# A change to a kernel

A Trainium2 kernel in Tile. Each change is traced through the code before it is run; then its result is given, and at the end why.

## The inputs

From the reference program:

~~~python
D_MODEL = 1024
BATCH = 1
SEQ = 1024
DEPTH = 1
DEC_BATCH = 1
DEC_SEQ = 64
PAST_LEN = 1024
CHUNK = 64
N_PREV_CHUNKS = 8
BAND_PAST = N_PREV_CHUNKS * CHUNK
BAND = BAND_PAST + CHUNK
HEAD_DIM = 64
H_A = 8
H_B = 8
WIDTH_A = H_A * HEAD_DIM
WIDTH_B = H_B * HEAD_DIM
MIX_WIDTH = WIDTH_A + WIDTH_B
IN_COLS = 3 * WIDTH_A + 3 * WIDTH_B + H_B
REL_CLIP = 128
Q_BLOCK = 128
N_MEM = 256
H_M = 4
HEAD_DIM_M = D_MODEL // H_M
D_FF = 2816
CONV_W = 3
EPS = 1e-6
kernel_name = "hybrid_chunk_band_fox_stream_step"
_drawn_inputs = setup_inputs
def setup_inputs(seed: int = 0) -> dict:
    key = jax.random.key(seed)
    ks = jax.random.split(key, 32)
    f32 = jnp.float32
    L = DEPTH
    la = min(BAND_PAST, PAST_LEN)
    def nrm(k, shape, scale=1.0):
        return jax.random.normal(k, shape, f32) * scale
    def gain(k, shape):
        return 1.0 + 0.1 * nrm(k, shape)
    return {
        'x_prompt': nrm(ks[0], (BATCH, SEQ, D_MODEL)),
        'x_sample': nrm(ks[1], (DEC_BATCH, DEC_SEQ, D_MODEL)),
        'cache_a_k': nrm(ks[2], (L, DEC_BATCH, la, H_A, HEAD_DIM)),
        'cache_a_v': nrm(ks[3], (L, DEC_BATCH, la, H_A, HEAD_DIM)),
        'cache_b_k': nrm(ks[4], (L, DEC_BATCH, PAST_LEN, H_B, HEAD_DIM)),
        'cache_b_v': nrm(ks[5], (L, DEC_BATCH, PAST_LEN, H_B, HEAD_DIM)),
        'cache_b_logf': jax.nn.log_sigmoid(3.0 + nrm(ks[6], (L, DEC_BATCH, PAST_LEN, H_B))),
        'cache_mem_k': nrm(ks[7], (L, DEC_BATCH, N_MEM, H_M, HEAD_DIM_M)),
        'cache_mem_v': nrm(ks[8], (L, DEC_BATCH, N_MEM, H_M, HEAD_DIM_M)),
        'state_conv': nrm(ks[9], (L, DEC_BATCH, CONV_W - 1, D_FF)),
        'mem_prompt': nrm(ks[10], (BATCH, N_MEM, D_MODEL)),
        'w_in': nrm(ks[11], (L, D_MODEL, IN_COLS), D_MODEL ** -0.5),
        'b_f': 3.0 + 0.1 * nrm(ks[12], (L, H_B)),
        'g_qa': gain(ks[13], (L, HEAD_DIM)),
        'g_ka': gain(ks[14], (L, HEAD_DIM)),
        'rel_bias': nrm(ks[15], (L, H_A, 2 * REL_CLIP + 1), 0.1),
        'g_qb': gain(ks[16], (L, HEAD_DIM)),
        'g_kb': gain(ks[17], (L, HEAD_DIM)),
        'w_o': nrm(ks[18], (L, MIX_WIDTH, D_MODEL), MIX_WIDTH ** -0.5),
        'g_norm1': gain(ks[19], (L, D_MODEL)),
        'g_norm2': gain(ks[20], (L, D_MODEL)),
        'g_mem': gain(ks[21], (L, D_MODEL)),
        'w_mq': nrm(ks[22], (L, D_MODEL, D_MODEL), D_MODEL ** -0.5),
        'w_mkv': nrm(ks[23], (L, D_MODEL, 2 * D_MODEL), D_MODEL ** -0.5),
        'g_mq': gain(ks[24], (L, HEAD_DIM_M)),
        'g_mk': gain(ks[25], (L, HEAD_DIM_M)),
        'w_mo': nrm(ks[26], (L, D_MODEL, D_MODEL), D_MODEL ** -0.5),
        'g_norm3': gain(ks[27], (L, D_MODEL)),
        'w_up': nrm(ks[28], (L, D_MODEL, 2 * D_FF), D_MODEL ** -0.5),
        'w_conv': nrm(ks[29], (L, CONV_W, D_FF), CONV_W ** -0.5),
        'b_conv': nrm(ks[30], (L, D_FF), 0.02),
        'w_down': nrm(ks[31], (L, D_FF, D_MODEL), D_FF ** -0.5),
    }
def setup_inputs(seed=0):
    import zlib
    import numpy as np
    out = dict(_drawn_inputs(seed))
    spreads = {}
    factors = {'cache_b_logf': 2.864,
     'g_qa': 7.228,
     'rel_bias': 8.0,
     'g_norm2': 4.99,
     'g_mq': 4.36,
     'b_conv': 5.477}
    for name, (base, spread) in spreads.items():
        noise = np.random.default_rng([zlib.crc32(name.encode()), seed]).standard_normal(out[name].shape)
        drawn = base * np.exp(spread * noise) if base else spread * noise
        out[name] = __import__('jax').numpy.asarray(drawn.astype(out[name].dtype))
    for name, factor in factors.items():
        out[name] = (out[name] * factor).astype(out[name].dtype)
    return out
~~~

## The kernel

This version passes the check below. Parts that the changes do not touch are left out, as marked.

~~~python
from contextlib import ExitStack
import concourse.bass as bass
import concourse.tile as tile
from concourse import mybir
from concourse._compat import with_exitstack
F32 = mybir.dt.float32
F32R = mybir.dt.float32r
ACT = mybir.ActivationFunctionType
ALU = mybir.AluOpType
AX = mybir.AxisListType
PSUM = bass.MemoryType.PSUM
DRAM = bass.MemoryType.DRAM
P = 128
T = 1024
S = 64
N = T + S
D = 1024
KT = 8
# ... lines 19 to 22 left out
SLOW = 7
LEFT = (4, 5, 6, 8)
PER = (4, 6, 7, 8, 6, 5, 6, 0, 0)
STAGE = 10
WARM = 20
EPS = 1e-6
# ... lines 29 to 32 left out
H, Q = N // 2, N // 4
ROWS = (0, 4, 1, 5, 2, 6, 3, 7)
NG = NF // 2
@with_exitstack
def hybrid_step(ctx: ExitStack, tc: tile.TileContext, i: dict, o: dict):
    nc = tc.nc
    act, dve, pool, pe = nc.scalar, nc.vector, nc.gpsimd, nc.tensor
    def f32(ap):
        return ap.bitcast(F32)
    act.preload_act_table_set("natural_log_exp_and_others")
    const = ctx.enter_context(tc.tile_pool(name="const", bufs=1, side="left"))
    dram = ctx.enter_context(tc.tile_pool(name="dram", bufs=1, space=DRAM))
# ... lines 45 to 48 left out
    gcol = const.tile([P, 4, KT], F32, name="gcol")
    mhalf = const.tile([P, 4], F32, name="mhalf")
    dve.memset(mhalf, -0.5)
    gk = const.tile([P, 2, 64], F32, name="gk")
    gd = const.tile([P, 2, 2], F32, name="gd")
    bfb = const.tile([P, 8], F32, name="bfb")
# ... lines 55 to 61 stand in the diff
        y = pl.tile([rows, n], F32, name="rsq_y", bufs=3)
        a = pl.tile([rows, n], F32, name="rsq_a", bufs=3)
        act.activation(y, ms, ACT.Ln)
        act.activation(y, y, ACT.Exp, scale=-0.5)
        dve.tensor_tensor(a, ms, y, op=ALU.mult)
        dve.scalar_tensor_tensor(a, a, -0.5, y, op0=ALU.mult, op1=ALU.mult)
        dve.scalar_tensor_tensor(out, a, 1.5, y, op0=ALU.add, op1=ALU.mult)
    small = ctx.enter_context(tc.tile_pool(name="small", bufs=1, side="left"))
    rstd1 = small.tile([P, 9], F32, name="rstd1")
    eps1 = small.tile([P, 9], F32, name="eps1")
    ssq = small.tile([P, 9], F32, name="ssq")
    flog = small.tile([P, 9, 8], F32, name="flog")
    ctok = small.tile([P, NT, 8], F32, name="ctok")
    stok = small.tile([P, 4], F32, name="stok")
# ... lines 76 to 81 stand in the diff
    wk = right.enter_context(tc.tile_pool(name="wk", bufs=1, side="right"))
    heads = ExitStack()
    wa = heads.enter_context(tc.tile_pool(name="wa", bufs=1, side="right"))
    def bank(tag):
        return ps.tile([P, 512], F32, name=tag, bufs=1 if tag in ("tq", "O") else 2)
    left = ExitStack()
    xp = left.enter_context(tc.tile_pool(name="xp", bufs=1, side="left"))
    weights = ExitStack()
    wp = weights.enter_context(tc.tile_pool(name="wp", bufs=1, side="left"))
# ... lines 91 to 93 left out
    def x_part(a, k, t0, n):
        return x2[a, t0 // 256][k // 4][:, k % 4, t0 % 256:t0 % 256 + n]
    xs = xp.tile([P, KT, 2, S], F32R, name="xs")
    def load_w(p, k):
        nw = 392 if p == 0 else 384
        raw = wp.tile([P, 392], F32, name="wraw", bufs=4)
        nc.sync.dma_start(raw[:, :nw], i["w0"][k] if p == 0 else i["w1"][p - 1, k])
        return raw
    def split_w(p, k, raw):
        nw = 392 if p == 0 else 384
        hi = wp.tile([P, 392], F32R, name="whi", bufs=12)
        lo = wp.tile([P, 392], F32R, name="wlo", bufs=12)
        act.copy(hi[:, :nw], raw[:, :nw])
# ... lines 107 to 117 stand in the diff
            xn = wk.tile([P, N], F32, name="s", bufs=4)
            nc.sync.dma_start(xn[:, :D], i["mem"][t * P:(t + 1) * P])
            act.activation(xn[:, :D], xn[:, :D], ACT.Square, scale=1.0 / 32, accum_out=msum[:, t:t + 1])
        dve.tensor_scalar(msum, msum, EPS, None, op0=ALU.add)
        rsq(wk, msum, rmem, 2)
        dve.tensor_scalar(emem, msum, EPS, None, op0=ALU.mult)
    xns = {}
    def load_stats(t):
        rows = P if t < NT else S
        xn = xns[t] = wk.tile([P, N], F32, name="s", bufs=4)
        nc.sync.dma_start(xn[:rows, :D], i["xn"][t * P:t * P + rows])
    def stats(t):
        rows = P if t < NT else S
        if t not in xns:
            load_stats(t)
        xn = xns.pop(t)
        act.activation(xn[:rows, :D], xn[:rows, :D], ACT.Square, scale=1.0 / 32, accum_out=ssq[:rows, t:t + 1])
    def stats_end(t0, t1):
        ms = wk.tile([P, 9], F32, name="ms1", bufs=2)
        n = t1 - t0
        dve.tensor_scalar(ms[:, :n], ssq[:, t0:t1], EPS, None, op0=ALU.add)
# ... lines 139 to 208 stand in the diff
        dve.tensor_reduce(m[:rows], sq[:rows].rearrange("p (h d) -> p h d", h=4), axis=AX.X, op=ALU.add)
        qk = wa.tile([P, 4, 2, 64], F32, name="qk", bufs=2)
        if kind == 0:
            pool.tensor_scalar(m[:rows], m[:rows], eps_ap, 1.0, op0=ALU.add, op1=ALU.mult)
            pool.tensor_tensor(r[:rows], m[:rows], mhalf[:rows, 0:4], op=ALU.pow)
            pool.tensor_tensor(qk[:rows], raw[:rows, :256].rearrange("p (h o d) -> p h o d", h=4, o=1).broadcast_to([rows, 4, 2, 64]),
                               r[:rows].rearrange("p (h o d) -> p h o d", o=1, d=1).broadcast_to([rows, 4, 2, 64]), op=ALU.mult)
        else:
            dve.tensor_scalar(m[:rows], m[:rows], eps_ap, None, op0=ALU.add)
            pool.tensor_tensor(r[:rows], m[:rows], mhalf[:rows, 0:4], op=ALU.pow)
            for h in range(4):
# ... lines 220 to 225 stand in the diff
        return qk, ko.rearrange("p h d -> p (h d)")
    def gained(*items, at_once=False):
        for n, (hi, lo, src, g, rows) in enumerate(items):
            if n == 0 or not at_once:
                for h, _, s, e, _ in items if at_once else items[n:n + 1]:
                    act.activation(h, s, ACT.Copy, scale=e)
            dve.scalar_tensor_tensor(lo, src[rows], g[rows], f32(hi[rows]), op0=ALU.mult, op1=ALU.subtract)
# ... lines 233 to 235 left out
    def weave(main, subs):
        j = 0
        for x, f in enumerate(main):
            f()
            while j * len(main) < len(subs) * (x + 1):
                subs[j]()
                j += 1
        for f in subs[j:]:
            f()
    def place(main, subs):
        for n, f in enumerate(main):
            f()
            for at, g in subs:
                if at == n:
                    g()
    def products(p, t):
        nw = 392 if p == 0 else 384
        pj = bank("pj")
        def one(n):
            k, (a, b) = n // 3, SPLIT[n % 3]
            pe.matmul(pj[:, :nw], x_part(a, k, t * P, P), wt[k][b][:, :nw], start=n == 0, stop=n == 3 * KT - 1)
        return pj, pieces(3 * KT, 3, one)
    def proj(p, t, pj):
# ... lines 259 to 261 left out
        raw = wa.tile([P, 256], F32, name="qkraw", bufs=2)
        act.copy(raw, pj[:, 0:256])
        sq = squares(pj[:, 0:256], P)
        vf = wa.tile([P, 2, 64], F32, name="vf", bufs=2)
        act.activation(vf.rearrange("p h d -> p (h d)"), pj[:, 256:384], ACT.Copy, scale=rstd1[:, t:t + 1])
        if p == 0:
            dve.scalar_tensor_tensor(flog[:, t], pj[:, 384:392], rstd1[:, t:t + 1], bfb, op0=ALU.mult, op1=ALU.add)
# ... lines 269 to 279 stand in the diff
            kind = p // 4
            gained((g.kh[:, :, c], g.kl[:, :, c], tq[:, 2:4], gd[:, kind, 1:2], ALL),
                   (g.q[:, :, c], g.q[64:, :, c], tq[:, 0:2], gd[:, kind, 0:1], LOWER), at_once=p == 0 and t < 4)
            vflat = vf.rearrange("p h d -> p (h d)")
            cols = slice((p % 4) * P, (p % 4) * P + P)
            if p >= 4:
                nc.sync.dma_start(o["bk"][t * P:(t + 1) * P, cols], kflat)
                nc.sync.dma_start(o["bv"][t * P:(t + 1) * P, cols], vflat)
            elif t >= 4:
                nc.sync.dma_start(o["ak"][(t - 4) * P:(t - 3) * P, cols], kflat)
                nc.sync.dma_start(o["av"][(t - 4) * P:(t - 3) * P, cols], vflat)
        return norm, turn
    def proj_sample(p, subs):
        nw = 392 if p == 0 else 384
        pj = bank("pj")
        def one(n):
            pe.matmul(pj[:, :nw], xs[:, n // 2].rearrange("p a t -> p (a t)"), wt[n // 2][n % 2][:, :nw], start=n == 0, stop=n == 2 * KT - 1)
        weave(pieces(2 * KT, 3, one), subs)
        sm = wa.tile([S, 392], F32, name="sm", bufs=1)
        act.copy(sm[:, :nw], pj[S:, :nw])
        dve.tensor_tensor(sm[:, :nw], pj[:S, :nw], sm[:, :nw], op=ALU.add)
        sq = squares(sm[:, 0:256], S)
        vf = wa.tile([P, 2, 64], F32, name="vf", bufs=2)
        act.activation(vf[:S].rearrange("p h d -> p (h d)"), sm[:, 256:384], ACT.Copy, scale=rstd1[:S, 8:9])
        if p == 0:
            dve.scalar_tensor_tensor(flog[:S, 8], sm[:, 384:392], rstd1[:S, 8:9], bfb[:S], op0=ALU.mult, op1=ALU.add)
        qk = ko = None
        def norm():
            nonlocal qk, ko
            qk, ko = qk_norm(p, sq, sm, eps1[:S, 8:9], S)
# ... lines 310 to 318 left out
    def forget():
# ... lines 320 to 338 left out
        def turned(c0):
# ... lines 340 to 342 left out
            tp = bank("tq").rearrange("p (a b) -> p a b", a=4)
# ... lines 344 to 350 left out
        def scan(n):
            nonlocal lt, cs
            cs = wk.tile([P, N], F32, name="s", bufs=4)
            if n == N:
                lt = wk.tile([P, N], F32, name="s", bufs=4)
                nc.sync.dma_start(lt[:8, 0:T], i["clogf"])
                dve.tensor_copy(lt[:8, T:N], ls)
            dve.tensor_tensor_scan(cs[:8, :n], lt[:8, :n], lt[:8, :n], 0.0, op0=ALU.add, op1=ALU.bypass)
            dve.tensor_scalar(lt[:8, :n], cs[:8, :n], -1.0, None, op0=ALU.mult)
            nc.sync.dma_start(negc if n == T else negs, lt[:8, :n])
        def back(n):
            tp = bank("tq").rearrange("p (a b) -> p a b", a=4)
            tf = tp.rearrange("p a b -> p (a b)")
            if n == T:
                for t in range(NT):
                    pe.transpose(tf[:, t * 8:t * 8 + 8], cs[:8, t * P:(t + 1) * P], ident[:8, :8])
                dve.tensor_copy(ctok.rearrange("p t h -> p (t h)"), tf[:, 0:64])
            else:
                pe.transpose(tf[:S, 0:8], cs[:8, T:N], ident[:8, :8])
                ev = tf[:S, 0:8].rearrange("p (q two) -> p q two", two=2)
# ... lines 371 to 378 stand in the diff
            if p < 4:
                t = wa.tile([P, T], F32, name="bias", bufs=2)[:, :640]
# ... lines 381 to 388 stand in the diff
                nc.sync.dma_start(t, negc[head:head + 1].broadcast_to([P, T]))
            bias[p, h] = t
    mixes = {}
    class Attn:
        def __init__(self, p, g, h):
            self.p, self.g, self.h = p, g, h
            self.lo = max(0, 2 * g - 4) if p < 4 else 0
# ... lines 396 to 398 left out
        def scores(self):
            self.s = {}
            return [lambda: self.score(0), lambda: self.score(1)]
        def score(self, j):
            p, g, h = self.p, self.g, self.h
            w0, t = self.window(j)
            n = (t - w0 + 1) * P
            s = wk.tile([P, N], F32, name="s", bufs=4)
            self.s[j] = s
            if p >= 4:
                head = 2 * (p - 4) + h
                pool.tensor_scalar(s[:, :n], bias[p, h][:, :n], ctok[:, t, head:head + 1], 1.0, op0=ALU.add, op1=ALU.mult)
                pool.affine_select(out=s[:, n - P:n], in_=s[:, n - P:n], compare_op=ALU.is_ge, fill=NEG, base=0,
                                   pattern=[[-1, P]], channel_multiplier=1)
                b = s[:, :n]
            else:
                b = bias[p, h][:, 640 - n:640]
            sp = ps.tile([P, 2, 512], F32, name="S", bufs=1).rearrange("p a b -> p (a b)")
            off = (w0 % 2) * P
            q = groups[p, g].q[:, h, j * P:(j + 1) * P]
            for kg in range(w0 // 2, t // 2 + 1):
                k0, k1 = max(w0, 2 * kg), min(t, 2 * kg + 1) + 1
                a = off + (k0 - w0) * P
                src = slice((k0 - 2 * kg) * P, (k1 - 2 * kg) * P)
                for m, kk in enumerate((groups[p, kg].kh, groups[p, kg].kl)):
                    pe.matmul(sp[:, a:a + (k1 - k0) * P], q, kk[:, h, src], start=m == 0, stop=m == 1)
            mx = wk.tile([P, 1], F32, name="mx", bufs=4)
            sm = wk.tile([P, 1], F32, name="ssum", bufs=4)
            dve.tensor_tensor_reduce(out=s[:, :n], in0=sp[:, off:off + n], in1=b, scale=-1.0, scalar=BIG,
                                     op0=ALU.add, op1=ALU.min, accum_out=mx)
            act.activation(s[:, :n], s[:, :n], ACT.Exp, bias=mx, scale=-1.0, accum_out=sm)
            dve.reciprocal(sm, sm)
            if j or p < 4:
                pool.tensor_scalar(s[:, :n], s[:, :n], sm, 1.0, op0=ALU.mult, op1=ALU.mult)
            else:
                act.activation(s[:, :n], s[:, :n], ACT.Copy, scale=sm)
        def values(self):
            (a0, a1), (b0, b1) = self.window(0), self.window(1)
            blocks = list(range(a0, b1 + 1))
            self.full = [b for b in blocks if b0 <= b <= a1]
            self.last = blocks[-1]
            self.pts = {}
            r = []
            chunks = [blocks[c:c + 4] for c in range(0, len(blocks), 4)]
            for n, ch in enumerate(chunks):
                r += [lambda ch=ch: self.turn(ch, 0), lambda ch=ch: self.turn(ch, 1)]
                if n:
                    r.append(lambda ch=chunks[n - 1]: self.sum(ch))
            return r + [lambda ch=chunks[-1]: self.sum(ch)]
        def turn(self, ch, j):
            if ch[0] not in self.pts:
                hi = wk.tile([P, 4, 2, P], F32R, name="pth", bufs=2)
                lo = wk.tile([P, 4, 2, P], F32R, name="ptl", bufs=2)
                for b in ch:
                    self.pts[b] = (hi, lo, b - ch[0])
            hi, lo, _ = self.pts[ch[0]]
            w0, w1 = self.window(j)
# ... lines 456 to 464 left out
        def sum(self, ch):
            p, g, h = self.p, self.g, self.h
            (a0, a1), (b0, b1) = self.window(0), self.window(1)
            first = ch[0] <= self.full[0] <= ch[-1]
# ... lines 469 to 471 left out
            for b in sorted(ch, key=lambda b: (b != self.full[0], b)):
                cols = slice(0 if b <= a1 else 1, 2 if b >= b0 else 1)
                hi, lo, x = self.pts[b]
# ... lines 475 to 479 left out
            if h == 0:
                mixes[p, g] = wa.tile([P, 256], F32, name="mix", bufs=2)
            mix = mixes[p, g]
            tmp = wa.tile([64, 256], F32, name="otmp", bufs=2)
            of = op.rearrange("p a b -> p (a b)")
            act.copy(tmp, of[64:])
# ... lines 486 to 488 left out
    todo, late, turns, ends, extra, held = [], [], [], [], [], []
    def substeps(slow=False):
        sc = todo[0].scores() if todo else []
        va = late.pop(0).values() if late else []
        if todo:
            late.append(todo.pop(0))
        ns, ts = [x for x, _ in turns], [x for _, x in turns]
        turns.clear()
        first = held[:]
        held[:] = ts if slow else []
        r = first[:1] + ns + first[1:] + sc[:1] + ends if slow else first + sc[:1] + ends + ns
        r += va[:1] + sc[1:] + va[1:-1] + ([] if slow else ts)
        ends[:] = va[-1:]
        return [f for f in r if f]
    def norms(*ts):
# ... lines 504 to 513 stand in the diff
        raw = raw_of["m", z] = quarter_tile(QUARTERS[z], "mraw", F32)
        nc.sync.dma_start(raw, i["memT"][4 * z:4 * z + 4].rearrange("k p t -> p k t"))
    def split_mem(k):
        z, raw = k // 4, raw_of["m", k // 4]
        if k % 4 == 0:
            mem[z] = [quarter_tile(x, f"m{x}") for x in QUARTERS]
        gained((mem[z][0][:, k % 4], mem[z][1][:, k % 4], raw[:, k % 4], gcol[:, 3, k:k + 1], ALL))
    def load_wm(n, z):
        raw = raw_of[n, z] = quarter_tile(QUARTERS[z], "mwraw", F32)
        nc.sync.dma_start(raw.rearrange("p k c -> p (k c)"), i["w_mkv"][n, z])
    def split_wm(n, y):
# ... lines 525 to 527 left out
        hi, lo = (t[:, c] for t in wm[n, z])
        raw = raw_of[n, z][:, c]
        act.copy(hi, raw)
        (dve if y % 2 else pool).tensor_tensor(lo, raw, f32(hi), op=ALU.subtract)
    def mem_piece(n, t, c):
        if c == 0:
            mpj[n, t] = bank("pj")
        for m in range(6 * c, 6 * c + 6):
            k, (a, b) = m // 3, SPLIT[m % 3]
            pe.matmul(mpj[n, t][:, :256], mem[k // 4][a][:, k % 4, t * P:(t + 1) * P], wm[n, k // 4][b][:, k % 4], start=m == 0, stop=m == 3 * KT - 1)
    beside = {2: [lambda z=z: load_mem(z) for z in range(2)], 4: [lambda z=z: load_wm(0, z) for z in range(2)],
              6: [lambda z=z: load_wm(1, z) for z in range(2)], 7: [lambda y=y: split_wm(0, y) for y in range(4)]}
# ... lines 540 to 545 stand in the diff
        nextw, rawq = [], []
# ... lines 547 to 556 stand in the diff
                subs = extra[:1] + subs[:2] + extra[1:] + subs[2:]
# ... lines 558 to 587 stand in the diff
            extra = [lambda p=np_, k=k, w=nextw, r=rawq.pop(0): w.append(split_w(p, k, r)) for k in range(6, KT)]
        if p == 0:
            forgetting = forget()
    weights.close()
    mp = left.enter_context(tc.tile_pool(name="mp", bufs=1, side="left"))
    kmd = dram.tile([4, 2, P, 256], F32, name="kmd")
    vmd = dram.tile([2, P, T], F32, name="vmd")
    gmk = mp.tile([P, 256], F32, name="gmk")
    nc.sync.dma_start(gmk, i["g_mk"].broadcast_to([P, 256]))
    kvs, stores, waiting = {}, [], []
    def flush(n):
        while len(waiting) > n:
            waiting.pop(0)()
    def mem_end(n, t):
        pj = mpj.pop((n, t))[:, :256]
        if n == 7:
            kv = wk.tile([P, 256], F32, name="sq", bufs=2)
# ... lines 605 to 609 left out
        if n < 4:
            ms = mp.tile([P, 1], F32, name="mms", bufs=2)
            r = mp.tile([P, 1], F32, name="mr", bufs=2)
            sq = wk.tile([P, 256], F32, name="sq", bufs=2)
            act.activation(sq, pj, ACT.Square, scale=1.0 / 16, accum_out=ms)
            dve.tensor_scalar(ms, ms, emem[:, t:t + 1], None, op0=ALU.add)
            rsq(mp, ms, r, 1)
            dve.scalar_tensor_tensor(kv, pj, r, gmk, op0=ALU.mult, op1=ALU.mult)
            waiting.append(lambda: nc.sync.dma_start(o["mk"][rows_, cols], kv))
        else:
# ... lines 620 to 625 left out
            else:
                waiting.append(store)
    def mem_turn(n, t):
        kv = kvs.pop((n, t))
        if n < 4:
            tq = bank("PT").rearrange("p (a b) -> p a b", a=4)
# ... lines 632 to 634 left out
            dve.tensor_copy(kt, tq[:, 0:2])
            waiting.append(lambda: nc.sync.dma_start(kmd[n].rearrange("d p t -> p d t")[:, :, t * P:(t + 1) * P], kt))
    class Sample:
        def __init__(self, p):
            self.p = p
            self.ctx = 512 if p < 4 else T
            self.nc = self.ctx // 512
            self.ck, self.cv = (i["cak"], i["cav"]) if p < 4 else (i["cbk"], i["cbv"])
        def load(self):
            p = self.p
            self.early = SAMPLES.index(p) < 4
            self.pl = mp if self.early else mq
# ... lines 647 to 654 left out
            for c in range(self.nc):
                raw = self.pl.tile([P, 4, 2, 64], F32, name="vraw", bufs=6 if self.early else 3)
                self.loaded = nc.sync.dma_start(raw.rearrange("p k h d -> p (k h d)"), self.cv[p % 4, c])
                self.v.append(raw)
        def load_bias(self):
            p, n = self.p, self.ctx + S
            b = self.s = wk.tile([P, N], F32, name="s", bufs=4)
# ... lines 662 to 668 stand in the diff
            p = self.p
            tq = bank("tq").rearrange("p (a b) -> p a b", a=4)
            heads = self.qd.rearrange("t (x h) (a d) -> t x h a d", x=2, a=2)
            for x in range(2):
                self.pair = self.pl.tile([S, 2, 64], F32, name="pair", bufs=2)
                pool.tensor_copy(self.pair, heads[:, x, :, 0])
                pe.transpose(tq[:, x, :S], self.pair.rearrange("t h d -> t (h d)"), ident[:S, :S])
            self.z = zeroed[self.early][SAMPLES.index(p) % 2]
            self.kn = self.pl.tile([P, S], F32, name="skn", bufs=2)
            for h in range(2):
                r = slice(h * S, h * S + S)
                act.activation(self.z[r, h], tq[r, 0, :S], ACT.Copy, scale=gd[r, p // 4, 0:1])
            dve.tensor_scalar(self.kn, tq[:, 1, :S], gd[:, p // 4, 1:2], None, op0=ALU.mult)
            if p >= 4:
                b = self.s
                pool.tensor_scalar(b, b, stok[:, p - 4:p - 3], 1.0, op0=ALU.add, op1=ALU.mult)
                for h in range(2):
                    r = slice(h * S, h * S + S)
                    pool.affine_select(out=b[r, T:N], in_=b[r, T:N], compare_op=ALU.is_ge, fill=NEG, base=0,
                                       pattern=[[-1, S]], channel_multiplier=1)
        def score(self):
            n, b = self.ctx, self.s
            mx = wk.tile([P, 2], F32, name="smx", bufs=2)
            sp = ps.tile([P, 2, 512], F32, name="S", bufs=1)
            sn = bank("tq").rearrange("p (a b) -> p a b", a=4)
            q = self.z.rearrange("p h t -> p (h t)")
            for c in range(self.nc):
                pe.matmul(sp[:, c], q, self.k[:, c * 512:(c + 1) * 512], start=True, stop=True)
            pe.matmul(sn[:, 0, :S], q, self.kn, start=True, stop=True)
            sf = sp.rearrange("p a b -> p (a b)")
            dve.tensor_tensor_reduce(out=b[:, :n], in0=sf[:, :n], in1=b[:, :n], scale=-1.0, scalar=BIG,
                                     op0=ALU.add, op1=ALU.min, accum_out=mx[:, 0:1])
            dve.tensor_tensor_reduce(out=b[:, n:n + S], in0=sn[:, 0, :S], in1=b[:, n:n + S], scale=-1.0, scalar=BIG,
                                     op0=ALU.add, op1=ALU.min, accum_out=mx[:, 1:2])
            n += S
            m1 = wk.tile([P, 1], F32, name="mx", bufs=4)
            sm = wk.tile([P, 1], F32, name="ssum", bufs=4)
            dve.tensor_tensor(m1, mx[:, 0:1], mx[:, 1:2], op=ALU.min)
            act.activation(b[:, :n], b[:, :n], ACT.Exp, bias=m1, scale=-1.0, accum_out=sm)
            self.r = sm
            dve.reciprocal(sm, sm)
# ... lines 710 to 726 left out
                self.op = ps.tile([P, 2, P], F32, name="O", bufs=1)[:, 0]
# ... lines 728 to 737 left out
        def out(self):
            tq = bank("PT").rearrange("p (a b) -> p a b", a=4)
# ... lines 740 to 742 left out
    units = [(n, t) for n in range(8) for t in range(2)]
# ... lines 744 to 773 left out
    ahead = [[samples[0].load], [samples[1].load], [samples[0].load_bias, samples[2].load], [samples[0].prep]]
# ... lines 775 to 785 left out
    class Stream:
# ... lines 787 to 790 left out
                raw = self.pl.tile([P, 4, P], F32, name="raw", bufs=3)
                nc.sync.dma_start(raw, srcs[self.n + len(self.raws)])
                self.raws.append(raw)
        def upto(self, n):
            while self.n < min(n, len(srcs)):
                raw = self.raws.pop(0)
                hi = self.pl.tile([P, 4, P], F32R, name="hi", bufs=4)
                lo = self.pl.tile([P, 4, P], F32R, name="lo", bufs=4)
# ... lines 799 to 827 left out
    first = [Product(2 * m, mixr, c, c == 2, apart=c == 0) for m, c in ((0, 0), (0, 1))]
    def parts(pl, name):
        return [[pl.tile([P, N + 4], F32R, name=f"{name}{x}{k}")[:, :N] for k in range(KT)] for x in range(2)]
    def open_left():
        nonlocal stream
        left.close()
        stream = Stream(late_left.enter_context(tc.tile_pool(name="wr", bufs=1, side="left")))
        x = late_left.enter_context(tc.tile_pool(name="x0", bufs=1, side="left")).tile([P, 384], F32, name="x0")
        ha = mixes.enter_context(tc.tile_pool(name="ha", bufs=1, side="left"))
# ... lines 837 to 846 left out
        def split_mix(n):
            k, c = place_of(n)
            hi, lo = (mixr[z][k][:, c] for z in range(2))
# ... lines 850 to 865 left out
    for x in range(len(samples) + 1):
        if not line and ha is None:
            ha, split, early_x = open_left()
# ... lines 869 to 880 left out
        subs = new[:1] + old[:2] + new[1:] + old[2:-1] + fin[:1] + old[-1:] + fin[1:]
        main = line[:PER[x]]
        del line[:PER[x]]
        if ha and x == left_at:
            pieces = first[0].pieces
            subs = new[:1] + old[:2] + split[0][:1] + new[1:] + split[0][1:2]
            subs += [lambda: stream.upto(1)] + old[2:-1] + split[0][2:4] + [lambda: stream.upto(2)]
            subs += [pieces[0], split[0][4], pieces[1], split[0][5]] + old[-1:] + [pieces[2], split[0][6], pieces[3], split[0][7]]
        elif ha:
            main = pieces[4:] + [f for two in zip(split[1], first[1].pieces) for f in two]
            subs = [lambda: stream.upto(4)] + subs
# ... lines 892 to 907 left out
    pl = ctx.enter_context(tc.tile_pool(name="pl", bufs=1, side="right"))
# ... lines 909 to 925 left out
    def project(j, x, order, firsts, res, out, nxt, gi, accs, after):
        acc = [row(tag) for tag in accs]
        for n, (m, c) in enumerate(order):
# ... lines 929 to 943 left out
            hi, lo = (nxt[z][m][:, c0:c0 + cn] for z in range(2))
# ... lines 945 to 948 left out
            else:
                sq = row("qlo", cn)
# ... lines 951 to 958 left out
    def after_o(c, acc):
        c0, cn = CHUNKS[c]
        st = bank("PT").rearrange("p (t z) -> p t z", z=2)
# ... lines 962 to 988 left out
        raw = kvraw.pop((h, what))
# ... lines 990 to 992 left out
    class Mem:
# ... lines 994 to 1015 left out
        def norm(self):
            st = bank("PT").rearrange("p (t z) -> p t z", z=2)
            ms = pl.tile([P, 3], F32, name="ms", bufs=2)
# ... lines 1019 to 1028 left out
        def score(self, t):
            if t == 0:
                self.sp = ps.tile([P, 2, 512], F32, name="S", bufs=1)
                self.s, self.sps = {}, {}
            sp = self.sp[:, t, :256] if t < 2 else bank("O")[:, :256]
            rows = self.rows[t]
            k = kv[self.h, "k" + (self.parts[-1][2] if t == 2 else "P")]
            n = 0
            for d in range(2):
                for a, b in SPLIT:
                    pe.matmul(sp[:rows], self.q[a][:, d, t * P:t * P + rows], k[b][:, d], start=n == 0, stop=n == 5)
                    n += 1
            self.sps[t] = sp
            self.mx = getattr(self, "mx", None) or {}
            mx = self.mx[t] = pl.tile([P, 1], F32, name="mx", bufs=4)
            dve.tensor_reduce(mx[:rows], sp[:rows], axis=AX.X, op=ALU.max)
# ... lines 1045 to 1064 left out
        def value(self, d):
# ... lines 1066 to 1073 left out
            for z in range(2):
                a, b = max(self.c0, z * H), min(self.c0 + self.cn, z * H + H)
                if a < b:
                    hi, lo = (oT[z][x][2 * self.h + d][:, a - z * H:b - z * H] for x in range(2))
# ... lines 1078 to 1093 left out
    for n, u in enumerate(mems):
        h, c = u.h, u.c
        a, b = (mems[n - 1] if n else None), (mems[n - 2] if n > 1 else None)
        subs = attending(a, b) + take()
# ... lines 1098 to 1125 left out
    def evict_mo(m, z, q0, q1, src, x):
# ... lines 1127 to 1133 left out
        else:
            sq = long_row("qlo")[:, :q1 - q0]
            act.activation(sq, x, ACT.Square, scale=1.0 / 32)
            (dve if z and m == ROWS[-1] else pool).tensor_tensor(accs[z][:, q0:q1], accs[z][:, q0:q1], sq, op=ALU.add)
    def two_parts(hi, lo, t, e=None):
        act.copy(hi, t)
        (e or dve).tensor_tensor(lo, t, f32(hi), op=ALU.subtract)
    def gained_parts(m, hi, lo, x):
        act.activation(hi, x, ACT.Copy, scale=g3[m])
        dve.scalar_tensor_tensor(lo, x, g3[m], f32(hi), op0=ALU.mult, op1=ALU.subtract)
# ... lines 1144 to 1146 left out
    for w, m in enumerate(ROWS):
        x = long_row("qhi")
        nc.sync.dma_start(x, x1d[m, :, 0:H])
        for q in range(2):
            n = 2 * w + q
            g = Product(32 + 2 * w, oT[0], (q * Q, Q), q == 1)
            subs = [(at - 8 * n, f) for at, f in last if 0 <= at - 8 * n < 8] + take()
# ... lines 1154 to 1158 left out
    for _, f in take():
# ... lines 1160 to 1177 left out
        dve.tensor_scalar(halves(a), both(w), EPS, None, op0=ALU.add)
        act.activation(y, a, ACT.Ln)
        act.activation(y, y, ACT.Exp, scale=-0.5)
# ... lines 1181 to 1187 left out
        return stream.pl.tile([P, 4, P], F32 if tag == "raw" else F32R, name=tag, bufs=3 if tag == "raw" else 4).rearrange("p k c -> p (k c)")
# ... lines 1189 to 1206 left out
    def prepare(g):
# ... lines 1208 to 1220 left out
        hi, lo = ops[n, what] = parts_.take()
# ... lines 1222 to 1285 left out
    def t4_parts():
        tsum["M4"] = []
        for j in range(4):
            lo = row_part("pth") if j == 0 else half_row(3 + j)
# ... lines 1290 to 1300 left out
    def add(out, w, t, op=ALU.add):
        dve.tensor_tensor(halves(out), both(w), halves(t), op=op)
    class Gate:
# ... lines 1304 to 1323 left out
        def conv(self, r):
            f, gp, t = self.f[r], gps[r], ts[r]
            for z in range(2):
                if r == 0 or z:
                    for a, b, s in SEGMENTS[z]:
                        dst = gp[:, z * H + a + s:z * H + b + s]
# ... lines 1330 to 1337 left out
            for z in range(2):
                for a, b, s in SEGMENTS[z]:
                    dst = t[:, z * H + a + s - 2:z * H + b + s - 2]
# ... lines 1341 to 1343 left out
    def value(gate, r, z, w, t):
        g = ts[r]
        for a, b, s in SEGMENTS[z]:
            dst = g[:, z * H + a + s - 2:z * H + b + s - 2]
# ... lines 1348 to 1432 left out
        S = sums[f]
# ... lines 1434 to 1446 left out
        S = sums[f]
# ... lines 1448 to 1459 left out
    def finish_down(what, m, w):
        k, z = {"M2": (m, 0), "M1": (m, 0), "M5": (m + 4, 1), "M3": (m, 1), "M6": (m, 1), "M7": (m + 4, 1), "M4": (m + 4, 0)}[what]
        dst = y_of(k, z)
# ... lines 1463 to 1496 left out
    opening = {"M2", "M1", "M5", "M6"}
    closing = {"M2", "M1", "M3", "M4"}
    for s, (what, f) in enumerate(steps):
# ... lines 1500 to 1515 left out
        for m in range(4):
            two = [(x, z) for x in ((s,) if f < NG - 2 else (s, s + 1)) for z in range(2)]
            for x, z in sorted(two, key=lambda v: v[1]) if m == 3 and what == "M4" else two:
                la, ra = down_ops[x]
                first, final = steps[x][1] == 0, steps[x][1] == NG - 1
# ... lines 1521 to 1535 left out
        for _ in range(len(later[what]) and 1):
# ... lines 1537 to 1626 left out
~~~

## The check

Each version is built for the chip and then run in the instruction-level simulator with its race detector on. The run must end, and the outputs must be finite and agree with the reference within bounds. A version can fail by a data race, a semaphore race, a deadlock, NaN or inf, wrong values, a read of memory that it has not written, or a refusal by the build. The simulator fills memory that was never written with NaN and refuses most reads of bytes that still belong to an earlier tile. Tile gives a tile its slot at its first write; tiles of one tag take their slots in the order in which the code first writes them, while other ready work may be reordered; a deadlock over slots is found when the kernel is built.

## Change 1, to the kernel above

~~~diff
--- before.py
+++ after.py
@@ -55,7 +55,7 @@
     mixd = dram.tile([8, P, T], F32, name="mixd")
     sqk = dram.tile([8, S, 512], F32, name="sqk")
     sv = dram.tile([8, S, P], F32, name="sv")
-    rows = dram.tile([8, P, 769], F32, name="rows")
+    rows = dram.tile([8, S, 769], F32, name="rows")
     negc = dram.tile([8, T], F32, name="negc")
     negs = dram.tile([8, N], F32, name="negs")
     def rsq(pl, ms, out, n, rows=P):
@@ -76,6 +76,8 @@
     msum, rmem, emem = (small.tile([P, 2], F32, name=x) for x in ("msum", "rmem", "emem"))
     dve.memset(flog, 0.0)
     dve.memset(ssq, 1.0)
+    two = small.tile([P, 2], F32, name="two")
+    dve.memset(two, 1.0)
     right = ExitStack()
     banks = ExitStack()
     ps = banks.enter_context(tc.tile_pool(name="ps", bufs=1, space=PSUM))
@@ -107,11 +109,8 @@
         e = dve if k % 2 and (p == 0 or k > 3) else pool
         e.tensor_tensor(lo[:, :nw], raw[:, :nw], f32(hi[:, :nw]), op=ALU.subtract)
         return hi, lo
-    def split_x(hi, lo, raw, k, first):
-        if k % 2 and first:
-            pool.tensor_scalar(hi, raw, gcol[:, 0, k:k + 1], 1.0, op0=ALU.mult, op1=ALU.mult)
-        else:
-            act.activation(hi, raw, ACT.Copy, scale=gcol[:, 0, k:k + 1])
+    def split_x(hi, lo, raw, k):
+        act.activation(hi, raw, ACT.Copy, scale=gcol[:, 0, k:k + 1])
         dve.scalar_tensor_tensor(lo, raw, gcol[:, 0, k:k + 1], f32(hi), op0=ALU.mult, op1=ALU.subtract)
     def mem_stats():
         for t in range(2):
@@ -139,70 +138,107 @@
         rsq(wk, ms[:, :n], rstd1[:, t0:t1], n)
         dve.tensor_scalar(eps1[:, t0:t1], ms[:, :n], EPS, None, op0=ALU.mult)
     def load_x(c, z):
-        n = 256 if c < 4 else S
-        if c in (1, 2):
+        if c < 4:
             raw = f32(wk.tile([P, 4, 2, P], F32R, name=("pth", "ptl")[z], bufs=2)).rearrange("p k a t -> p k (a t)")
+            nc.sync.dma_start(raw, i["xT"][4 * z:4 * z + 4, :, c * 256:c * 256 + 256].rearrange("k p t -> p k t"))
         else:
-            raw = wk.tile([P, N], F32, name="s", bufs=4)[:, :4 * n].rearrange("p (k t) -> p k t", k=4)
-        nc.sync.dma_start(raw, i["xT"][4 * z:4 * z + 4, :, c * 256:c * 256 + n].rearrange("k p t -> p k t"))
+            raw = wk.tile([P, N], F32, name="s", bufs=4)[:, :KT * S].rearrange("p (k t) -> p k t", k=KT)
+            nc.sync.dma_start(raw, i["xT"][:, :, T:N].rearrange("k p t -> p k t"))
         return raw
     def split_col(c, k, raw):
-        if c < 4 and k % 4 == 0:
+        if k % 4 == 0:
             for a, part in enumerate(("hi", "lo")):
                 x2.setdefault((a, c), []).append(quarter_tile(part, f"x{part}"))
-        dst = [xs[:, k, a] for a in range(2)] if c == 4 else [x_part(a, k, c * 256, 256) for a in range(2)]
-        split_x(*dst, raw[:, k % 4], k, c == 0)
-    def columns(c, z, raw=None):
-        raw = raw or load_x(c, z)
-        return [lambda k=k: split_col(c, k, raw) for k in range(4 * z, 4 * z + 4)]
+        split_x(*[x_part(a, k, c * 256, 256) for a in range(2)], raw, k)
+    def columns(c, z, raw):
+        return [lambda k=k: split_col(c, k, raw[:, k % 4]) for k in range(4 * z, 4 * z + 4)]
+    def sample_columns(raw):
+        def gain():
+            pool.tensor_tensor(raw, raw, gcol[:, 0].rearrange("p (k o) -> p k o", o=1).broadcast_to([P, KT, S]), op=ALU.mult)
+        def split():
+            act.copy(xs[:, :, 0], raw)
+            dve.tensor_tensor(xs[:, :, 1], raw, f32(xs[:, :, 0]), op=ALU.subtract)
+        return [gain, split]
     def load_rows(p):
         for head in range(2 * p, 2 * p + 2):
-            nc.sync.dma_start(rows[head], i["table"][head:head + 1].broadcast_to([P, 769]))
+            nc.sync.dma_start(rows[head], i["table"][head:head + 1].broadcast_to([S, 769]))
     warm = bank("tq")
     for _ in range(WARM):
         pe.transpose(warm[:, :P], ident, ident)
-    wraws, xraws = [load_w(0, 0)], [wk.tile([P, N], F32, name="s", bufs=4)[:, :1024].rearrange("p (k t) -> p k t", k=4) for _ in range(2)]
-    def load_x0(a, b):
-        nc.sync.dma_start(xraws[a // 4][:, a % 4:a % 4 + b - a], i["xT"][a:b, :, 0:256].rearrange("k p t -> p k t"))
-    load_x0(0, 2)
-    nc.sync.dma_start(gcol, i["gcol"].rearrange("n p k -> p n k"))
-    wraws.append(load_w(0, 1))
-    load_x0(2, 4)
-    wraws += [load_w(0, k) for k in (2, 3)]
-    load_x0(4, 8)
-    for k in (4, 6):
-        raw = wa.tile([P, T], F32, name="bias", bufs=2)[:, :784].rearrange("p (k c) -> p k c", k=2)
-        nc.sync.dma_start(raw, i["w0"][k:k + 2].rearrange("k p c -> p k c"))
-        wraws += [raw[:, 0], raw[:, 1]]
-    for t in range(2):
-        load_stats(t)
-    xraws += [load_x(1, z) for z in range(2)]
-    wt = []
+    quads = [wk.tile([P, N], F32, name="s", bufs=4)[:, :1024].rearrange("p (k t) -> p k t", k=2) for _ in range(4)]
+    wraws = []
     for k in range(KT):
-        wt.append(split_w(0, k, wraws[k]))
-        split_col(0, k, xraws[k // 4])
+        if k < 4:
+            wraws.append(load_w(0, k))
+        else:
+            if k % 2 == 0:
+                raw = wa.tile([P, T], F32, name="bias", bufs=2)[:, :784].rearrange("p (k c) -> p k c", k=2)
+            nc.sync.dma_start(raw[:, k % 2], i["w0"][k])
+            wraws.append(raw[:, k % 2])
+        nc.sync.dma_start(quads[k // 2][:, k % 2], i["xT"][k, :, 0:512])
+        if k == 0:
+            nc.sync.dma_start(gcol, i["gcol"].rearrange("n p k -> p n k"))
     nc.sync.dma_start(bfb, i["b_f"].broadcast_to([P, 8]))
     for d in range(2):
         nc.sync.dma_start(gd[d * 64:(d + 1) * 64], i["gqkT"])
     for kind in range(2):
         nc.sync.dma_start(gk[:, kind], i["gqk"][kind, 1:2].broadcast_to([P, 64]))
-    xraws += [load_x(2, z) for z in range(2)]
-    for t in (2, 3):
-        load_stats(t)
+    xraws = {2: [load_x(2, z) for z in range(2)]}
     load_rows(0)
     ramp = [len(nc.cur_bb.bb.instructions)]
+    quad = [bank(tag) for tag in ("tq", "O", "PT", "PT")]
+    wt = []
+    def square(k):
+        raw, total = quads[k // 2][:, k % 2], quads[0][:, 0]
+        if k % 2:
+            dve.scalar_tensor_tensor(raw, raw, 1.0 / 1024, raw, op0=ALU.mult, op1=ALU.mult)
+        else:
+            act.activation(raw, raw, ACT.Square, scale=1.0 / 32)
+        if k:
+            pool.tensor_tensor(total, total, raw, op=ALU.add)
+    def quad_mm(k, t, a, b):
+        pe.matmul(quad[t][:, :392], x_part(a, k, t * P, P), wt[k][b][:, :392], start=k == 0 and a + b == 0, stop=k == KT - 1 and b == 1)
+    def stats4():
+        st = bank("pj")[:, :8].rearrange("p (t z) -> p t z", z=2)
+        for t in range(4):
+            pe.matmul(st[:, t], quads[0][:, 0, t * P:t * P + P], two, start=True, stop=True)
+        ms = wk.tile([P, 9], F32, name="ms1", bufs=2)
+        dve.tensor_scalar(ms[:, :4], st[:, :, 0], EPS, None, op0=ALU.add)
+        rsq(wk, ms[:, :4], rstd1[:, 0:4], 4)
+        dve.tensor_scalar(eps1[:, 0:4], ms[:, :4], EPS, None, op0=ALU.mult)
+    TERMS = ((0, 0), (1, 0), (0, 1))
+    for k in range(KT):
+        wt.append(split_w(0, k, wraws[k]))
+        for c in range(2):
+            split_col(c, k, quads[k // 2][:, k % 2, c * 256:c * 256 + 256])
+        if k:
+            square(k - 1)
+        if k == KT - 1:
+            square(k)
+        else:
+            for a, b in TERMS:
+                for t in range(4):
+                    quad_mm(k, t, a, b)
+    for z in range(2):
+        for f in columns(2, z, xraws[2][z]):
+            f()
+    for t in range(4):
+        for a, b in TERMS:
+            quad_mm(KT - 1, t, a, b)
+        if t == 1:
+            stats4()
     class Group:
         def __init__(self):
             self.kh = wa.tile([P, 2, 256], F32R, name="kh", bufs=5)
             self.kl = wa.tile([P, 2, 256], F32R, name="kl", bufs=5)
             self.v = wa.tile([P, 2, 2, 2, 64], F32R, name="v", bufs=5)
-            self.q = wa.tile([P, 2, 256], F32R, name="q", bufs=2)
+            self.q = None
     groups = {}
     def squares(src, rows):
         sq = wk.tile([P, 256], F32, name="sq", bufs=2)
         act.activation(sq[:rows], src, ACT.Square, scale=0.125)
         return sq
-    def qk_norm(p, sq, raw, eps_ap, rows):
+    def qk_norm(p, sq, raw, eps_ap, rows, stored=True):
         kind = p // 4
         m = wa.tile([P, 4], F32, name="m", bufs=3)
         r = wa.tile([P, 4], F32, name="r", bufs=3)
@@ -220,6 +256,8 @@
                 pool.tensor_scalar(qk[:rows, h],
                                    raw[:rows, h * 64:(h + 1) * 64].rearrange("p (o d) -> p o d", o=1).broadcast_to([rows, 2, 64]),
                                    r[:rows, h:h + 1], 1.0, op0=ALU.mult, op1=ALU.mult)
+        if not stored:
+            return qk, None
         ko = wa.tile([P, 2, 64], F32, name="ko", bufs=2)
         pool.tensor_tensor(ko[:rows], qk[:rows, 2:4].rearrange("p h a d -> p (h a d)")[:, 64:192].rearrange("p (h d) -> p h d", h=2),
                            gk[:rows, kind:kind + 1].broadcast_to([rows, 2, 64]), op=ALU.mult)
@@ -269,11 +307,13 @@
         qk = kflat = None
         def norm():
             nonlocal qk, kflat
-            qk, kflat = qk_norm(p, sq, raw, eps1[:, t:t + 1], P)
+            qk, kflat = qk_norm(p, sq, raw, eps1[:, t:t + 1], P, p >= 4 or t >= 4)
             dve.tensor_copy(g.v[:, j, :, 0], vf)
             dve.tensor_tensor(g.v[:, j, :, 1], vf, f32(g.v[:, j, :, 0]), op=ALU.subtract)
         def turn():
             tq = bank("tq").rearrange("p (a b) -> p a b", a=4)
+            if g.q is None:
+                g.q = wa.tile([P, 2, 256], F32R, name="q", bufs=2)
             for h in range(4):
                 pe.transpose(tq[:, h], qk[:, h].rearrange("p a d -> p (a d)"), ident)
             c = slice(j * P, j * P + P)
@@ -371,8 +411,8 @@
                 dve.tensor_copy(stok[0:S], ev[:, :, 0])
                 act.copy(stok[S:P], ev[:, :, 1])
         return [[logs]] + [[lambda a=a: turned(a)] for a in (0, 4, 8)] + [[lambda: scan(T)], [lambda: back(T), lambda: scan(N)], [lambda: back(N)]]
-    def toeplitz(head, q, n, c=0):
-        return bass.AP(rows.tensor, rows.offset + head * P * 769 + 128 + 769 * c, [[768, q], [1, n]])
+    def toeplitz(head, n):
+        return bass.AP(rows.tensor, rows.offset + head * S * 769 + 128, [[768, S], [1, n]])
     bias = {}
     def load_bias(p):
         for h in range(2):
@@ -381,8 +421,8 @@
                 head = 2 * p + h
                 dve.memset(t[0:64, 576:640], NEG)
                 dve.memset(t[64:128, 0:64], NEG)
-                nc.sync.dma_start(t[0:64, 0:576], toeplitz(head, 64, 576))
-                nc.sync.dma_start(t[64:128, 64:640], toeplitz(head, 64, 576, 64))
+                nc.sync.dma_start(t[0:64, 0:576], toeplitz(head, 576))
+                nc.sync.dma_start(t[64:128, 64:640], toeplitz(head, 576))
             else:
                 t = wa.tile([P, T], F32, name="bias", bufs=2)
                 head = 2 * (p - 4) + h
@@ -504,10 +544,6 @@
         return [lambda t=t: stats(t) for t in ts] + [lambda: stats_end(ts[0], ts[-1] + 1)]
     def scale_gain():
         dve.tensor_scalar(gd[:, :, 0], gd[:, :, 0], 0.125, None, op0=ALU.mult)
-    early = {1: lambda: (norms(0, 1) + columns(1, 0, xraws[2]), []),
-             2: lambda: (columns(1, 1, xraws[3]), [scale_gain] + norms(2, 3) + columns(2, 0, xraws[4]) + [lambda: load_bias(0)]),
-             3: lambda: (columns(2, 1, xraws[5]), norms(4, 5)), 4: lambda: ([], columns(3, 0)), 5: lambda: ([], columns(3, 1) + norms(6)),
-             6: lambda: ([], norms(7, 8) + columns(4, 0) + columns(4, 1))}
     mem, wm, mpj, raw_of = {}, {}, {}, {}
     QUARTERS = ("hi", "lo")
     def load_mem(z):
@@ -540,6 +576,38 @@
     for z in range(2):
         beside.setdefault(4 + z, []).extend(lambda k=k: split_mem(k) for k in range(4 * z, 4 * z + 4))
     forgetting = []
+    units = [Attn(0, g, h) for g in range(4) for h in range(2)]
+    mains, norm_of, turn_of = {}, {}, {}
+    def evict(t):
+        pj = quad[t] if t < 4 else mains[t]
+        norm_of[t], turn_of[t] = proj(0, t, pj)
+    def E(t):
+        return [lambda: evict(t)]
+    def Z(t):
+        return [lambda: norm_of[t]()]
+    def R(t):
+        return [lambda: turn_of[t]()]
+    def U(n, j):
+        return [lambda: units[n].score(j)]
+    def V(n):
+        units[n].s = {}
+        return units[n].values()
+    xraw3 = [None, None]
+    def load_x3(z):
+        xraw3[z] = load_x(3, z)
+    def split_x3(z):
+        return [lambda k=k: split_col(3, k, xraw3[z][:, k % 4]) for k in range(4 * z, 4 * z + 4)]
+    xsraw = []
+    def split_xs():
+        return [lambda n=n: sample_columns(xsraw[0])[n]() for n in range(2)]
+    opening = {
+        4: E(0) + [scale_gain, lambda: load_bias(0)] + E(1) + Z(0) + [lambda: load_x3(0), lambda: load_x3(1)] + E(2) + Z(1) + E(3)
+           + [lambda: load_stats(4), lambda: load_stats(5)] + R(0),
+        5: Z(2) + U(0, 0) + R(1) + norms(4, 5) + Z(3) + U(0, 1) + split_x3(0) + E(4) + U(1, 0),
+        6: split_x3(1) + R(2) + U(1, 1) + V(0) + [lambda: load_stats(6)] + Z(4) + R(3) + U(2, 0) + E(5) + norms(6),
+        7: V(1) + [lambda: load_stats(7), lambda: xsraw.append(load_x(4, 0))] + U(2, 1) + Z(5) + R(4) + norms(7) + U(3, 0) + E(6) + split_xs(),
+        8: V(2) + U(3, 1) + Z(6) + R(5) + U(4, 0) + E(7) + V(3) + U(4, 1) + norms(8) + R(6)}
+    units[4].s = {}
     for p, np_ in zip(PAIRS, PAIRS[1:] + (None,)):
         if p:
             wt = nextw
@@ -547,10 +615,14 @@
         if p:
             load_bias(p)
         for t in range(NT):
-            subs = substeps(p == 0 and t < SLOW) if p or t != 1 else []
-            if p == 0 and t in early:
-                ahead, behind = early[t]()
-                subs = subs[:t == 3] + ahead + subs[t == 3:] + behind
+            if p == 0 and t < 4:
+                continue
+            if p == 0:
+                subs = opening[t]
+            else:
+                subs = substeps()
+                if (p, t) == (1, 1):
+                    subs += substeps()
             if np_ is None:
                 subs += beside.get(t, [])
             if t == 0:
@@ -558,30 +630,32 @@
                 extra = []
             elif forgetting:
                 subs += forgetting.pop(0)
-            if t % 2 == 0 and t:
+            if p and t % 2 == 0 and t:
                 todo += [Attn(p, t // 2 - 1, h) for h in range(2)]
-            if p == 0 and t < 2:
-                opened = products(p, t) if t == 0 else opened
-                if t:
-                    pj, main = products(p, t)
-                    weave([f for two in zip(opened[1], main) for f in two], subs)
-                    turns += [proj(p, 0, opened[0]), proj(p, 1, pj)]
+            pj, main = products(p, t)
+            weave(main, subs)
+            if p:
+                turns.append(proj(p, t, pj))
             else:
-                pj, main = products(p, t)
-                weave(main, subs)
-                turns.append(proj(p, t, pj))
-            if t == 3 and p < 3:
+                mains[t] = pj
+            if t == (3 if p else 4) and p < 3:
                 load_rows(p + 1)
             if p == 0 and t == 5:
                 ramp.append(len(nc.cur_bb.bb.instructions))
-            if np_:
-                if t > 3:
-                    nextw.append(split_w(np_, t - 4, rawq.pop(0)))
-                rawq.append(load_w(np_, t))
+            for k in (2 * t - 8, 2 * t - 7) if p == 0 else (t,) if np_ else ():
+                if (t > 5 if p == 0 else t > 3):
+                    nextw.append(split_w(np_, k - 4, rawq.pop(0)))
+                rawq.append(load_w(np_, k))
             if p == PAIRS[3] and t == 4:
                 mem_stats()
-        subs = substeps()
-        todo += [Attn(p, 3, h) for h in range(2)]
+        if p:
+            subs = substeps()
+            todo += [Attn(p, 3, h) for h in range(2)]
+        else:
+            subs = opening[8]
+            todo += units[5:]
+            late.append(units[4])
+            turns.append((lambda: norm_of[7](), lambda: turn_of[7]()))
         turns.append(proj_sample(p, subs))
         if np_:
             nextw += [split_w(np_, k, rawq.pop(0)) for k in range(4, 6)]
@@ -662,7 +736,7 @@
             for h in range(2):
                 r = slice(h * S, h * S + S)
                 if p < 4:
-                    nc.sync.dma_start(b[r, :n], toeplitz(2 * p + h, S, n))
+                    nc.sync.dma_start(b[r, :n], toeplitz(2 * p + h, n))
                 else:
                     nc.sync.dma_start(b[r, :n], negs[2 * (p - 4) + h:2 * (p - 4) + h + 1].broadcast_to([S, n]))
         def prep(self):
~~~

### Trace

**Step 1: inventory.**
- `rows`: DRAM tile from [8,128,769] to [8,64,769]. `load_rows`, `toeplitz`, `load_bias` and `Sample.load_bias` follow.
- New SBUF tile `two` [P,2] in `small`, set to 1.0.
- `split_x`: the Pool branch is gone.
- `load_x`: c<4 uses `pth`/`ptl`. The sample columns use one `s` tile with all eight k, through `sample_columns`.
- Opening: four `quads` in tag `s`; w0 4..7 in two `bias` tiles; four accumulators in `tq`, `O`, `PT`, `PT`; `square` and `stats4` (a `pj` bank).
- `Group.q` is made in `turn`; `qk_norm` gets `stored`.
- Pair 0 runs t=4..8 from the table `opening`; `early` is removed.
- Pair 0 loads two weights per t; `todo`, `late` and `turns` are filled by hand; (1,1) calls `substeps` twice.

**Step 2: table rows.** Does the shorter `rows` give the same bias? `toeplitz` row r starts at head·64·769 + 128 + 768r, which is row r, column 128−r. For r=63 that is column 65; the end for n=576 is 128+575 = 703, below 769. The old second half started at 128+769·64, thus row 64+r, column 128−r. All rows hold the same table, so both halves read equal data. The largest r is 63, inside 64 rows, and the head stride matches the new shape.

**Step 3: first loads.** `quads` are four `s` tiles of 1088, viewed [P,2,512]; k writes `quads[k // 2][:, k % 2]` from `xT[k, :, 0:512]`. `wraw` holds k=0..3 in four slots. `bias` tiles are made at k=4 and k=6, and both halves are written before `split_w`. `gcol` is loaded before the first split in code. Every byte read has a writer.

**Step 4: sums of squares.** Is x squared before it is split? `split_col` for k stands before `square(k)`, so Tile orders the in-place write after those reads. k=0 becomes (x/32)², k=1 becomes (x/1024)·x; both are x²/1024. Pool adds SBUF operands into `quads[0][:, 0]`. `stats4` multiplies the 128 token columns by `two`: both operands are fp32, the output is [P,2] in PSUM, and each is a single start/stop matmul. The start flags share a bank, but no later matmul accumulates there, so the cleared bits harm nothing (the Trainium skill's PSUM page: bits are cleared, not data). The result is the mean, followed by EPS and `rsq`, as `stats_end` does.

**Step 5: four open accumulations.** Each t has its own bank, and `start` is true only for k=0 with a+b=0. k=0..6 are issued in the loop; k=7 afterwards, with (0,1) last carrying `stop`. That makes 24 per bank, as `products` does. The zero-region hazard needs a shared bank; `tq`, `O` and two `PT` are distinct, and `pj` is a fifth. Banks: 1+1+2+2 (`S`)+2 = 8. `R(0)` needs `tq`, released by `E(0)` in the same list; `V(0)` at t=6 needs `O` and `PT`, released by E(1)..E(3) at t=4.

**Step 6: staged tiles of pair 0.** `qkraw`, `sq`, `vf` and `qk` have two slots.
- t=4: E0 E1 Z0 E2 Z1 E3 R0. E2 reuses what Z0 released, E3 what Z1 released; `vf` is not read by turns below t=4.
- t=5: Z2 needs `qk` of R0; Z3 comes after R1; E4 after Z2.
- t=6: R2, Z4, R3, E5.
- t=7: Z5 after R3, R4, E6. E6 needs `vf` 4, which R4 stores first.
- t=8: Z6, R5, E7, R6; then the sample's `vf` needs 6, stored by R6.
No reuse precedes its release. `pj`: t=6 needs bank 4, read by E4 at t=5; the sample needs bank 6, read by E6 at t=7.

**Step 7: statistics.** E4 follows `norms(4, 5)`; E5 comes at t=6; `norms(6)` precedes E6, `norms(7)` precedes E7, and `norms(8)` precedes the sample's scale. `eps1` columns 0..3 come from `stats4`.

**Step 8: attention order.** U(0,0) reads only key block 0, written by R0; U(0,1) follows R1. U(2,0) follows R2, U(2,1) follows R3, U(4,0) follows R4, U(4,1) follows R5. `V(0)` needs v from Z0 and Z1; `V(2)` needs Z2 and Z3. `V(n)` sets `units[n].s = {}` while the dict is built, before any score runs; unit 4 is set separately. `q` has two slots: R4 reuses group 0's after U(1,1), R6 reuses group 1's after U(3,1).

**Step 9: `s` slots.** Can four be exceeded?
- t=5: units hold 3 after the stats tiles go. U(1,1) makes 4; `V(0)` frees two before `load_stats(6)`.
- t=6: unit 1 (2), stats 6, U(2,0): 4.
- t=7: `V(1)` frees two; stats 7, sample x and U(2,1) give 4; `norms(7)` frees one before U(3,0).
- t=8: never above 4.
`pth`/`ptl`: c=2 and c=3 fill two each; c=2 is split before `V(0)`, c=3 before `V(1)`.

**Step 10: sample columns.** raw [P,8,64] is multiplied by `gcol[:, 0]` broadcast along tokens on Pool, SBUF only. hi and lo then fill both halves of `xs` at t=7, before `proj_sample`. The product equals the old one.

**Step 11: weights and q names.** t=4..7 load k=0..7; splits of 0..3 occur at t=6,7, popping before each append, so `rawq` never exceeds 4. `whi` reaches 8+4=12. k=4,5 follow the sample as before. `kflat` is None only for p<4 and t<4, where no store reads it. `units`, `two` and `opening` are rebound later, after their last early use.

**Step 12: handover.** `todo` is units 5,6,7, `late` unit 4, `turns` norm 7 and the sample. (1,0) scores 5, with R7 at its end; (1,1) scores 6 and 7, before `logs`. The old state then is the same: unit 7 in `late`. R(1,0)'s `q` needs units 4 and 5, done at t=0. PAIRS is left out, but `load_rows(p + 1)` from pair 0 and `forget` before any p≥4 fit pair 1 next. `load_bias(1)` waits for bias slots that units 5..7 still read, in code after it; the previous version had the same shape with units 6 and 7, and neither of those scores needs a pair-1 bias, so no cycle closes.

**Step 13: left unseen.** `quarter_tile`, `Attn.window` and the use of `ramp` are left out. x tiles are now first written c0,c1,c0,c1; `load_mem` at t=2 needs one slot per tag, and c0's are free by then. By t=4, c1's are free too.

**Step 14: weighing.** No fault was found. The riskiest new access is the in-place square and sum in `quads` under the split readers, closed by the code order of `split_col` before `square(k - 1)` and Tile's tracking. Remaining risk is a slot cycle in the dense table or in hidden lines. The forecast is a pass.

Verdict before the run: it passes the check (chance of passing: 80 in 100).

### Result

The version passed the check.

## Why change 1 passed

A near version produced NaN or inf:

~~~text
NonfiniteError: rows_75 has 36864 nan elements, 100%
~~~

From that version to this one:

~~~diff
--- before.py
+++ after.py
@@ -639,5 +639,5 @@
             else:
                 mains[t] = pj
-            if t == 3 and p < 3:
+            if t == (3 if p else 4) and p < 3:
                 load_rows(p + 1)
             if p == 0 and t == 5:
~~~

The place that could most easily have broken is the fetch of the bias rows for pair 1. Pair 0 now skips its first four trips with `if p == 0 and t < 4: continue`. A guard at trip 3 can therefore never fire for p=0. The changed line `if t == (3 if p else 4) and p < 3` moves pair 0's call to t=4, where `load_rows(1)` writes `rows[2]` and `rows[3]`. `load_bias(1)` reads them through `toeplitz(head, 576)` only after pair 0's loop has ended.

The near version keeps `if t == 3 and p < 3`. Its pairs 1 and 2 still fetch for pairs 2 and 3, and `load_rows(0)` stands in the opening, so only heads 2 and 3 stay unwritten. One toeplitz read covers 64 × 576 = 36864 elements, exactly the message's count, and 100% of them are NaN in `rows_75`. The message names no head; likely it is head 2, the first that `load_bias(1)` reads.

The rule is stated under "The check": the simulator fills memory that was never written with NaN. In the kernel before the change, pair 0 ran t=3, so the old guard fired. A chip run of either version: not run.

The trace in hindsight. The pass rests mainly on the slot and order counts of steps 5 to 9, which agree with the code on recount. The riskiest line was barely tested. Step 1 does not list the changed guard, and step 12 says only "`load_rows(p + 1)` from pair 0", without setting it against the `continue` for t<4. Step 12 leans on the left-out PAIRS, and step 13 guesses at the slots of `quarter_tile`. The result settles those doubts, the in-place sum in `quads` and a slot cycle for the build and simulator.

To carry over. When a change makes a loop skip its first trips for one case, list every guard in the body that tests the trip number, and check that each one-time load still fires for that case before its first reader.
